# A change to a kernel

A Trainium2 kernel in raw Bass. Each change is traced through the code before it is run; then its result is given, and at the end why.

## The inputs

From the reference program:

~~~python
D_MODEL = 2048
BATCH = 1
SEQ = 256
DEPTH = 2
N_MIXERS = 2
N_DN_LAYERS = (DEPTH + 1) // 2
N_S5_LAYERS = DEPTH // 2
DN_K_HEADS = 16
DN_V_HEADS = 32
DN_HEAD_DIM = 128
DN_KEY_DIM = DN_K_HEADS * DN_HEAD_DIM
DN_VAL_DIM = DN_V_HEADS * DN_HEAD_DIM
DN_CONV_DIM = 2 * DN_KEY_DIM + DN_VAL_DIM
DN_CONV_K = 5
DN_CHUNK = 64
DN_IN_DIM = DN_CONV_DIM + DN_VAL_DIM + 4 * DN_V_HEADS
S5_GROUP = 16
S5_GROUPS = D_MODEL // S5_GROUP
S5_STATE = 64
S5_DT_MIN = 1e-3
S5_DT_MAX = 1e-1
FFN_HIDDEN = -(-8 * D_MODEL // (3 * 256)) * 256
RMS_EPS = 1e-6
kernel_name = "hybrid_deltanet_s5_encoder"
_drawn_inputs = setup_inputs
def setup_inputs(seed: int = 0) -> dict:
    key = jax.random.key(seed)
    ks = iter(jax.random.split(key, 40))
    nrm = lambda shape, s: jax.random.normal(next(ks), shape, jnp.float32) * s
    gain = lambda shape: 1.0 + nrm(shape, 0.05)
    D, F = D_MODEL, FFN_HIDDEN
    G, P, Q = S5_GROUPS, S5_STATE, S5_GROUP
    nd, ns = N_DN_LAYERS, N_S5_LAYERS
    return {
        "x": nrm((BATCH, SEQ, D), 1.0),
        "c": nrm((BATCH, D), 1.0),
        "mod_w": nrm((DEPTH, D, 6 * D), D ** -0.5),
        "mod_b": nrm((DEPTH, 6 * D), 0.01),
        "norm_pre_mix": gain((DEPTH, D)),
        "norm_post_mix": gain((DEPTH, D)),
        "norm_pre_ffn": gain((DEPTH, D)),
        "norm_post_ffn": gain((DEPTH, D)),
        "dn_w_in": nrm((nd, D, DN_IN_DIM), D ** -0.5),
        "dn_conv_w": nrm((nd, DN_CONV_K, DN_CONV_DIM), DN_CONV_K ** -0.5),
        "dn_a_log": jnp.log(jax.random.uniform(next(ks), (nd, 2, DN_V_HEADS), jnp.float32, 1.0, 16.0)),
        "dn_dt_bias": 1.0 + nrm((nd, 2, DN_V_HEADS), 0.1),
        "dn_norm_w": gain((nd, DN_HEAD_DIM)),
        "dn_w_out": nrm((nd, DN_VAL_DIM, D), DN_VAL_DIM ** -0.5),
        "s5_w_in": nrm((ns, D, D), D ** -0.5),
        "s5_lam_re": -0.5 * jnp.exp(nrm((ns, 2, G, P), 0.05)),
        "s5_lam_im": math.pi * jnp.arange(P, dtype=jnp.float32) + nrm((ns, 2, G, P), 0.05),
        "s5_log_step": jax.random.uniform(next(ks), (ns, 2, G), jnp.float32,
                                          math.log(S5_DT_MIN), math.log(S5_DT_MAX)),
        "s5_b_re": nrm((ns, 2, G, P, Q), (2 * Q) ** -0.5),
        "s5_b_im": nrm((ns, 2, G, P, Q), (2 * Q) ** -0.5),
        "s5_c_re": nrm((ns, 2, G, Q, P), (2 * P) ** -0.5),
        "s5_c_im": nrm((ns, 2, G, Q, P), (2 * P) ** -0.5),
        "s5_d": nrm((ns, D), 1.0),
        "s5_w_glu": nrm((ns, D, D), D ** -0.5),
        "s5_w_out": nrm((ns, D, D), D ** -0.5),
        "ffn_w_gate": nrm((DEPTH, D, F), D ** -0.5),
        "ffn_w_up": nrm((DEPTH, D, F), D ** -0.5),
        "ffn_w_down": nrm((DEPTH, F, D), F ** -0.5),
    }
def setup_inputs(seed=0):
    import zlib
    import numpy as np
    out = dict(_drawn_inputs(seed))
    spreads = {}
    factors = {'dn_dt_bias': 62.168,
     's5_lam_re': 200.0,
     'dn_a_log': 8.0,
     's5_lam_im': 28.664,
     's5_log_step': 38.072,
     's5_b_re': 38.264,
     's5_b_im': 38.4,
     's5_c_re': 38.632,
     's5_c_im': 38.16}
    for name, (base, spread) in spreads.items():
        noise = np.random.default_rng([zlib.crc32(name.encode()), seed]).standard_normal(out[name].shape)
        drawn = base * np.exp(spread * noise) if base else spread * noise
        out[name] = __import__('jax').numpy.asarray(drawn.astype(out[name].dtype))
    for name, factor in factors.items():
        out[name] = (out[name] * factor).astype(out[name].dtype)
    return out
~~~

## The kernel

This version passes the check below. Parts that the changes do not touch are left out, as marked.

~~~python
import math
from contextlib import ExitStack
import concourse.bass as bass
from concourse import mybir
ALU = mybir.AluOpType
ACT = mybir.ActivationFunctionType
F32 = mybir.dt.float32
F32R = mybir.dt.float32r
I32 = mybir.dt.int32
AX_X = mybir.AxisListType.X
ds = bass.ds
P = 128
# ... lines 13 to 15 left out
TILE = 2048
# ... lines 17 to 23 left out
class Chain:
    def __init__(self, eng, sem):
        self.eng, self.sem, self.n, self.off = eng, sem, 0, 0
    def link(self, ins):
# ... lines 28 to 33 stand in the diff
        assert self.n - self.start == per, (self.n - self.start, per)
        self.n, self.off = self.start + per * trips, 0
def trunk(nc, a, out):
    T, D = a["x"].shape[1], a["x"].shape[2]
    KT = D // P
    NT = T // P
    FT = a["ffn_w_gate"].shape[2] // P
    VH = a["dn_a_log"].shape[2]
    KH = VH // 2
    DV = VH * P
    QOFF, KOFF, VOFF, ZOFF, ABOFF = 0, KH * P, 2 * KH * P, 2 * KH * P + DV, 2 * KH * P + 2 * DV
    CK = a["dn_conv_w"].shape[1]
    PAD = CK // 2
    G, PS, Q = a["s5_b_re"].shape[2:5]
    GP = G // 2
    NJ = G * Q // P
# ... lines 50 to 53 left out
    with ctx:
        def sb(name, cols, dt=F32):
            return ctx.enter_context(nc.sbuf_tensor(name, [P, cols], dt))[:, :]
        def sem(name):
            return ctx.enter_context(nc.semaphore(name))
        def dram(name, shape):
            return nc.dram_tensor(name, shape, F32).ap()
        raw = sb("raw", RAW * TILE).rearrange("p (s n) -> p s n", s=RAW)
        whi = sb("whi", 2 * TILE, F32R).rearrange("p (s n) -> p s n", s=2)
        wlo = sb("wlo", 2 * TILE, F32R).rearrange("p (s n) -> p s n", s=2)
        hhi = sb("hhi", KT * T, F32R).rearrange("p (k t) -> p k t", k=KT)
        hlo = sb("hlo", KT * T, F32R).rearrange("p (k t) -> p k t", k=KT)
        shi = sb("shi", 2 * T, F32R).rearrange("p (s t) -> p s t", s=2)
        slo = sb("slo", 2 * T, F32R).rearrange("p (s t) -> p s t", s=2)
        ident = sb("ident", P)
        ones = sb("ones", P)
        normc = sb("normc", 128)
        modb = sb("modb", 192).rearrange("p (l n) -> p l n", l=2)
        modc = sb("modc", 192).rearrange("p (l n) -> p l n", l=2)
# ... lines 73 to 79 stand in the diff
        convw = sb("convw", 320).rearrange("p (j t) -> p j t", j=CK)
        convh = sb("convh", 20).rearrange("p (t j) -> p t j", t=4)
        mkq = sb("mkq", 512).rearrange("p (d m i) -> p d m i", d=2, m=2)
        m1 = sb("m1", 256).rearrange("p (d i) -> p d i", d=2)
        mlv = sb("mlv", 2 * LV * 64).rearrange("p (l d n) -> p l d n", l=LV, d=2)
        junk = sb("junk", 512)
        ps = ctx.enter_context(nc.psum_tensor("ps", [P, 8, 512], F32))[:, :, :]
        A = ctx.enter_context(nc.sbuf_tensor("arena", [P, ARENA], F32))[:, :]
        taken = [0]
        def region(at, n):
            assert at + n <= ARENA, at + n
            taken[0] = at + n
            return A[:, at:at + n]
# ... lines 93 to 97 left out
        yact = region(14336, 1024)
# ... lines 99 to 114 left out
        cbuf = region(26112, 1040).rearrange("p (t n) -> p t n", t=4)
        QSs = four(A[:, 18432:18944], 4)
        Osb = four(A[:, 18944:19456], 4)
# ... lines 118 to 126 stand in the diff
        fth = region(21504, 1024).rearrange("p (s n) -> p s n", s=2)
        ftt = region(22528, 1024).rearrange("p (s n) -> p s n", s=2)
        xbuf = region(0, 4096).rearrange("p (c n) -> p c n", c=2)
        xn = region(4096, 4096).rearrange("p (c n) -> p c n", c=2)
# ... lines 131 to 134 left out
        cnat = region(12288, 4096).rearrange("p (r d j s) -> p r d j s", r=2, d=2, j=NJ)
# ... lines 136 to 156 left out
        more = region(23552, 2 * TILE).rearrange("p (s n) -> p s n", s=2)
        ring4 = [raw[:, 0, :], raw[:, 1, :], more[:, 0, :], more[:, 1, :]]
# ... lines 159 to 164 stand in the diff
        hi_ready = sem("hi_ready")
        w_used = sem("w_used")
        acts = sem("act_chain")
        dves = sem("dve_chain")
# ... lines 169 to 171 left out
        params_T = sem("params_T")
        params_ready = sem("params_ready")
# ... lines 174 to 182 stand in the diff
        x_new = sem("x_new")
        ss_x = sem("ss_x")
# ... lines 185 to 190 stand in the diff
        ab_dve = sem("ab_dve")
        gT_ps = sem("gT_ps")
        rows_stored = sem("rows_stored")
        tbl_ready = sem("tbl_ready")
        cbuf_ready = sem("cbuf_ready")
# ... lines 196 to 238 left out
        oT_ready = sem("oT_ready")
# ... lines 240 to 264 left out
        ysum_ready = sem("ysum_ready")
# ... lines 266 to 293 left out
        def load(sp, n0, i, per, j, src, view=None):
# ... lines 295 to 308 left out
        def landed(eng, n0, i, per, j):
            ring, base, sems = (RAW, 0, raw_landed) if n0 < n_dout else (RAW4, n_dout, ring_landed)
            eng.wait_ge(sems[(n0 - base + j) % ring], i * (per // ring * 16) + 16 * ((n0 - base + j) // ring + 1))
# ... lines 312 to 317 left out
        def split_lo(dve, n0, npr, j, m0, mpr, jm, i):
            dve.wait_ge(hi_ready, i * mpr + (m0 + jm + 1))
            dve.tensor_tensor(wlo[:, (m0 + jm) % 2, :], slot(n0, j),
                              whi[:, (m0 + jm) % 2, :].bitcast(F32), ALU.subtract).then_inc(raw_used, 1)
# ... lines 322 to 367 left out
        def bc(v, n):
            return v.unsqueeze(2).to_broadcast([P, v.shape[1], n])
        def rep(v, n):
            return v.unsqueeze(1).to_broadcast([P, n, v.shape[1]])
        def norm_col(which, layer):
            at = (which * 2 + layer) * KT
            return normc[:, at:at + KT]
        SUB = [dict(layer=s // 2, pre=0 if s % 2 == 0 else 2, post=1 if s % 2 == 0 else 3,
                    sh=0 if s % 2 == 0 else 3, sc=1 if s % 2 == 0 else 4, gt=2 if s % 2 == 0 else 5)
               for s in range(4)]
        gwrow_of = [gwrow_mix, gwrow_ffn, gwrow_mix, gwrow_ffn]
        def mod_cols(layer, chunk):
# ... lines 380 to 386 stand in the diff
        def _(sp):
            rows = pin
            sp.dma_start(xbuf, a["x"][0].rearrange("(c p) n -> p c n", p=P)).then_inc(x_landed, 16)
# ... lines 390 to 403 left out
            for d in range(2):
                r = 64 * d + 32
                sp.dma_start(small[r:r + 32, 0:1], a["dn_a_log"][0, d, :].rearrange("(h o) -> h o", o=1)).then_inc(params_in, 16)
                sp.dma_start(small[r:r + 32, 1:2], a["dn_dt_bias"][0, d, :].rearrange("(h o) -> h o", o=1)).then_inc(params_in, 16)
# ... lines 408 to 423 left out
            with sp.Fori(0, KH) as h:
                head_tiles(h)
            def load_x(s):
                src = a["x"][0] if s == 0 else x_dram[s - 1]
                sp.wait_ge(w_used, post_m[s])
                if s > 0:
# ... lines 430 to 436 stand in the diff
                wg, wu = a["ffn_w_gate"][layer], a["ffn_w_up"][layer]
                lm, lp = loops
# ... lines 439 to 463 left out
            sp.wait_ge(oT_ready, KH)
# ... lines 465 to 477 left out
            sp.wait_ge(h_ready, 3)
# ... lines 479 to 490 left out
            sp.wait_ge(ysum_ready, NJ + 1)
# ... lines 492 to 514 left out
        def run(eng, trips, body):
            if trips == 1:
                body(0)
            else:
                with eng.Fori(0, trips) as i:
                    body(i)
        @block.tensor
        def _(pe):
            def finish_mod(f):
                layer, chunks, acc = FINALS[f]
                pe.wait_ge(raw_used, mod_ends[f])
                for n in range(len(chunks)):
                    for k in range(KT):
# ... lines 528 to 538 stand in the diff
                    for c in range(NT):
                        mm = pe.transpose(ps[:, k // 2, (k % 2) * T + c * P:(k % 2) * T + (c + 1) * P],
                                          xn[:, c, k * P:(k + 1) * P], ident)
                    if k % 2:
                        mm.then_inc(xnT_ps, 1)
# ... lines 544 to 551 left out
            def half_tile(h, k, prev):
# ... lines 553 to 556 left out
                if j < 2:
                    if k == 0 and prev:
                        pe.wait_ge(cbuf_ready, h * 2 - 1)
                    mm = fm_block(pe, ps[:, QK_BANK, j * T:(j + 1) * T], s, half * 8 * P, P, 8, 8 * half,
                                  half == 0, half == 1)
                elif j < 4:
                    if k == 4 and prev:
                        pe.wait_ge(cbuf_ready, h * 2)
# ... lines 565 to 577 left out
            def core(h, nxt):
# ... lines 579 to 703 left out
            pe.wait_ge(mod_ready, 1)
            pre_norm(0)
            pe.wait_ge(h_ready, 1)
            split_ready(pe, n_ab, 1, 0, m_ab, 1, 0, 0)
            fm_block(pe, ps[:, 4, 0:T], m_ab % 2, 0, P, KT, 0, True, True).then_inc(w_used, 1)
            pe.wait_ge(ab_dve, 3)
            for n in range(4):
                src = abw[:, 1 if n < 2 else 2, (n % 2) * P:(n % 2 + 1) * P]
                mm = pe.transpose(ps[:, 5, n * P:(n + 1) * P], src, ident)
            mm.then_inc(gT_ps, 1)
            pe.wait_ge(tbl_ready, 1)
            for k in range(12):
# ... lines 716 to 741 stand in the diff
            pe.wait_ge(h_ready, 3)
            square(n_sin, m_sin, 0)
            pe.wait_ge(s5_dve, 1)
            for n in range(4):
                mm = pe.transpose(ps[:, 2, n * P:(n + 1) * P], s5w[:, S5OUT[n], :], ident)
# ... lines 747 to 768 left out
            def y(j, q):
                g, d = q // 2, q % 2
                if q == 0:
                    pe.wait_ge(cj_ready, j + 2)
                    pe.wait_ge(ysum_ready, j + 1)
# ... lines 774 to 783 left out
            def s5_tile(j, more):
# ... lines 785 to 790 left out
                if more:
                    bu(j + 1, 0)
                y(j, 7)
                if more:
# ... lines 795 to 798 left out
            bu(0, 1, True)
# ... lines 800 to 816 stand in the diff
        @block.gpsimd
        def _(pool):
            ch = Chain(pool, pools)
            def select(view, pattern, base, cm, op=ALU.is_ge, fill=0.0):
                ch.link(pool.affine_select(out=view, in_=view, compare_op=op, fill=fill, base=base,
                                           pattern=pattern, channel_multiplier=cm))
            pool.sem_inc(psin_ready, 4)
            pool.memset(small, 0.0).then_inc(consts_ready, 1)
            ch.link(pool.memset(ones, 1.0))
            ch.link(pool.memset(ident, 0.0))
# ... lines 827 to 839 left out
            ch.link(pool.memset(mlv, -1.0))
# ... lines 841 to 848 left out
            for d in range(2):
                pool.dma_start(g_rows[d * VH:(d + 1) * VH, :], abw[64 * d + 32:64 * d + 64, 1, :]).then_inc(rows_stored, 16)
                pool.dma_start(b_rows[d * VH:(d + 1) * VH, :], abw[64 * d:64 * d + 32, 2, :]).then_inc(rows_stored, 16)
            pool.wait_ge(mod_ps, 1)
            pool.memset(macc, 0.0).then_inc(macc_zero, 1)
            pool.wait_ge(rows_stored, 64)
            def core(h, later):
                if later:
                    pool.wait_ge(oss_ready, h + 1)
                    pool.wait_ge(og_ready, h)
                    pool.wait_ge(oT_ps, h)
                for d in range(2):
                    for dst, src in ((grow, g_rows), (brow, b_rows)):
                        pool.dma_start(dst[:, 4 * d:4 * d + 4, :].rearrange("p (v c) i -> p v (c i)", v=2),
                                       src[ds(h * 2 + d * VH, 2), :].partition_broadcast(P)).then_inc(rows_landed, 16)
                if later:
                    pool.wait_ge(tt_ps, h * (2 * LV))
                for d in range(2):
                    pool.wait_ge(e_ready, h * 2 + (d + 1))
                    pool.wait_ge(rows_landed, h * 64 + 64)
                    pool.tensor_tensor(Bm[:, 4 * d:4 * d + 4, :], eD[:, d * 512:(d + 1) * 512].rearrange("p (u i) -> p u i", u=4),
                                       brow[:, 4 * d:4 * d + 4, :], ALU.mult).then_inc(eb_ready, 1)
                for d in range(2):
                    pool.wait_ge(km_ready, h + 1)
                    for v in range(2):
                        mm = pool.tensor_tensor(Aqk[:, 4 * d + 2 * v:4 * d + 2 * v + 2, :], km[:, d, 1, :, :],
                                                eD[:, d * 512 + v * 256:d * 512 + (v + 1) * 256].rearrange("p (u i) -> p u i", u=2),
                                                ALU.mult)
                    mm.then_inc(aqk_ready, 1)
            core(0, False)
            with pool.Fori(0, KH - 1) as h:
# ... lines 880 to 886 stand in the diff
            pool.memset(macc4[:, 0:2, :], 0.0).then_inc(macc_zero, 1)
            pool.wait_ge(s5_ready, 1)
            ch.link(pool.memset(gmask, 0.0))
            for sgn in range(2):
                for e in range(2):
                    v = gmask[64 * e:64 * e + 64, sgn, :].rearrange("p (g e c) -> p g e c", g=4, e=2)[:, :, e, :]
                    ch.link(pool.memset(v, 1.0 if sgn == 0 else -1.0))
            ch.link(pool.iota(iota, pattern=[[1, T]], base=0, channel_multiplier=0,
# ... lines 895 to 911 left out
            def s5_tile(j, more):
# ... lines 913 to 918 left out
                for q in range(8):
# ... lines 920 to 925 left out
                    if q == 3 and more:
                        operands(j + 1)
            operands(0)
# ... lines 929 to 934 stand in the diff
            IDT = ACT.Identity
            def post(s):
                act.wait_ge(w_used, post_m[s])
                for n in range(8):
# ... lines 939 to 958 stand in the diff
                        for j in range(4):
# ... lines 960 to 963 left out
            def gate_tanh_of(q, r, m_done):
                act.wait_ge(w_used, m_done)
                act.wait_ge(hid_ready, q + 1)
                act.activation(fth[:, r, :], ps[:, r, :], ACT.Tanh, scale=0.5).then_inc(gate_tanh, 1)
            def gateup(n0, m0, q0, lm, lp):
# ... lines 969 to 978 left out
                with act.Fori(0, lp) as i:
# ... lines 980 to 986 stand in the diff
                    act.activation(cbuf[:, :, edge], ones[:, 0:4 * PAD].rearrange("p (t n) -> p t n", t=4), IDT,
                                   scale=0.0)
                act.activation(cbuf[:, 0:2, PAD:PAD + T], ps[:, QK_BANK, :].rearrange("p (t n) -> p t n", t=2),
                               IDT).then_inc(cbuf_ready, 1)
# ... lines 991 to 996 stand in the diff
                act.activation(eD, yact, ACT.Tanh, scale=0.5).then_inc(silu_tanh, 1)
                act.wait_ge(w_used, h * 6 + (m_head + 6))
                act.activation(zth.rearrange("p u i -> p (u i)"), ps[:, Z_BANK, :], ACT.Tanh, scale=0.5).then_inc(z_tanh, 1)
                nxt(3)
                act.wait_ge(tok_ps, h + 1)
                act.wait_ge(oss_ready, h + 1)
                for u in range(4):
                    m = act.activation(junk[:, u * P:(u + 1) * P], ps[:, TT[0], u * P:(u + 1) * P], ACT.Square,
                                       accum_out=small[:, 32 + u:33 + u])
                m.then_inc(ss_ready, 1)
                nxt(4)
                act.wait_ge(qkT_ps, h + 1)
                act.activation(qkT.rearrange("p u i -> p (u i)"), ps[:, XY[0], :], IDT).then_inc(qkT_ready, 1)
# ... lines 1010 to 1013 left out
                for d in range(2):
                    for v in range(2):
# ... lines 1016 to 1021 stand in the diff
                                   IDT).then_inc(t0_ready, 1)
                for l in range(LV):
                    for d in range(2):
# ... lines 1025 to 1033 stand in the diff
                    act.activation(Vn[:, 4 * d:4 * d + 4, :].rearrange("p (v c) i -> p v c i", v=2)[:, :, d, :],
                                   ps[:, XY[d], 0:256].rearrange("p (v i) -> p v i", v=2), IDT).then_inc(u0_ready, 1)
                for d in range(2):
                    act.wait_ge(ks_ps, h * 4 + (2 * d + 2))
                    for v in range(2):
                        u = 4 * d + 2 * v + 1 - d
                        m = act.activation(QSs[:, 2 * v + 1 - d, :], ps[:, TT[d], 256 + v * P:256 + (v + 1) * P], IDT,
                                           scale=cols[:, 3, u:u + 1])
                    m.then_inc(qs_ready, 1)
                for d in range(2):
                    act.wait_ge(v1_ps, h * 2 + (d + 1))
                    act.activation(Vn[:, 4 * d:4 * d + 4, :].rearrange("p (v c) i -> p v c i", v=2)[:, :, 1 - d, :],
                                   ps[:, XY[d], 0:256].rearrange("p (v i) -> p v i", v=2), IDT).then_inc(v1_ready, 1)
                act.wait_ge(o_ready, h + 1)
                act.wait_ge(ss_ready, h + 1)
# ... lines 1049 to 1054 stand in the diff
            act.sem_inc(fm_done, 2)
            act.sem_inc(oss_ready, 1)
            act.sem_inc(bT_ready, 1)
            act.wait_ge(params_ready, 1)
            ch.link(act.activation(cond, misc[:, 0:KT], ACT.Tanh, scale=0.5))
            act.wait_ge(mod_ready, 1)
# ... lines 1061 to 1063 left out
            act.activation(abw[:, 2, :], abw[:, 1, :], ACT.Tanh, scale=0.5)
            ch.link(act.activation(abw[:, 3, :], abw[:, 0, :], ACT.Abs))
            act.activation(small[:, 2:3], small[:, 0:1], ACT.Exp)
            act.activation(abw[:, 3, :], abw[:, 3, :], ACT.Exp, scale=-1.0).then_inc(ab_act, 1)
# ... lines 1068 to 1070 left out
            act.activation(tbl[:, 3, :, :], tbl[:, 0, :, :], ACT.Exp).then_inc(ab_act, 1)
            for j in range(6):
# ... lines 1073 to 1082 stand in the diff
            gateup(n_gu0, m_gu0, 0, LOOPM, 3)
            act.wait_ge(hid_ready, 2 + FT // 2)
            stream(n_dn0, m_dn0, FT, LOOPM, hid)
            post(1)
            pre_norm(2)
            def square(n0, m0, q0, evacuate):
                def pair(i, r, after):
                    split_hi(act, n0, 4, 2 * r + 1, m0, 4, 2 * r + 1, i)
                    if after:
                        split_hi(act, n0, 4, 2 * after[1], m0, 4, 2 * after[1], after[0])
# ... lines 1093 to 1101 left out
            square(n_sin, m_sin, 0, lambda i, r: act.activation(
                uT[:, ds(i * 4 + 2 * r, 2), :], ps[:, r, :].rearrange("p (b t) -> p b t", b=2), IDT).then_inc(fm_done, 1))
            act.wait_ge(s5_dve_a, 1)
            act.activation(s5w[:, 5, :], s5w[:, 3, :], ACT.Tanh, scale=0.5).then_inc(s5_act_a, 1)
            act.wait_ge(s5_dve_a, 2)
            act.activation(s5w[:, 9, :], s5w[:, 8, :], ACT.Sin, scale=TWO_PI)
            act.activation(s5w[:, 10, :], s5w[:, 8, :], ACT.Sin, scale=TWO_PI / 2).then_inc(s5_act_a, 1)
            def bu_operands(j):
# ... lines 1110 to 1112 left out
                act.activation(uj, uT[:, ds(j, 1), :].rearrange("p o t -> p (o t)"), IDT).then_inc(bT_ready, 1)
            def s5_tile(j, more):
                for q in range(8):
# ... lines 1116 to 1123 left out
                    act.activation(t[:, 0, :], angabs[:, q % 2, :], ACT.Sin, scale=-TWO_PI,
                                   bias=small[:, 60:61]).then_inc(trig_ready, 1)
# ... lines 1126 to 1131 left out
            act.wait_ge(ysum_ready, NJ + 1)
            for half in range(2):
                act.activation(ysb[:, 8 * half:8 * half + 8, :], ysb[:, 8 * half:8 * half + 8, :], ACT.Gelu).then_inc(gelu_done, 1)
            for half in range(2):
                act.wait_ge(gelu_done, half + 1)
                act.activation(hhi[:, 8 * half:8 * half + 8, :], ysb[:, 8 * half:8 * half + 8, :], IDT).then_inc(h_hi, 1)
            def glu_out(i, r):
                act.activation(fth[:, r, :], ps[:, r, :], ACT.Tanh, scale=0.5).then_inc(glu_tanh, 1)
# ... lines 1140 to 1147 left out
            post(3)
        @block.vector
        def _(dve):
            ch = Chain(dve, dves)
            link = ch.link
            tt, ts, stt = dve.tensor_tensor, dve.tensor_scalar, dve.scalar_tensor_tensor
            def finish_mod(f):
                layer, chunks, _ = FINALS[f]
                dve.wait_ge(mod_ps, f + 1)
                lo, n = chunks[0] * KT, len(chunks) * KT
# ... lines 1158 to 1185 stand in the diff
                    op0=ALU.add, op1=ALU.mult)
                dve.wait_ge(ss_x, s + 1)
# ... lines 1188 to 1199 stand in the diff
                    def body(i):
                        for j in range(4):
# ... lines 1202 to 1240 left out
            def load_convw(h):
                for t, first in ((0, 0), (1, KH)):
                    dve.tensor_copy(convh[:, t, :], convw[:, :, ds(h + first, 1)].rearrange("p j o -> p (j o)"))
                link(dve.tensor_copy(convh[:, 2:4, :].rearrange("p t j -> p j t"), convw[:, :, ds(h * 2 + 2 * KH, 2)]))
# ... lines 1245 to 1261 stand in the diff
                dve.wait_ge(silu_tanh, h + 1)
                dve.wait_ge(conv_done, h + 1)
                stt(out=yact, in0=eD, scalar=1.0, in1=yact, op0=ALU.add, op1=ALU.mult).then_inc(act_done, 1)
                dve.wait_ge(z_tanh, h + 1)
                zview = lambda v: v.rearrange("p (c v i) -> p v c i", c=2, v=2)
                for v in range(2):
                    m = stt(out=zg[:, 2 * v:2 * v + 2, :], in0=zth.rearrange("p (c v) i -> p v c i", v=2)[:, v],
                            scalar=1.0, in1=zview(ps[:, Z_BANK, :])[:, v], op0=ALU.add, op1=ALU.mult)
                m.then_inc(zg_ready, 1)
                nxt(3)
# ... lines 1272 to 1293 left out
                for d in range(2):
# ... lines 1295 to 1300 left out
                    tt(Sm[:, 4 * d:4 * d + 4, :], Sm[:, 4 * d:4 * d + 4, :], rep(ident, 4), ALU.add).then_inc(s0_ready, 1)
                for l in range(LV):
                    for d in range(2):
                        dve.wait_ge(x_ps, at_level(h, l, d))
                        tt(Xm[:, d, :, :], ps[:, XY[d], 0:256].rearrange("p (u n) -> p u n", u=4),
                           rep(mlv[:, l, d, :], 4), ALU.mult).then_inc(xm_ready, 1)
# ... lines 1307 to 1350 left out
            ts(misc[:, 32:33], misc[:, 32:33], 0.5, None, ALU.mult).then_inc(params_ready, 1)
# ... lines 1352 to 1365 left out
            dve.tensor_copy(abw[:, 1, :], ps[:, 4, 0:T]).then_inc(ab_dve, 1)
            dve.wait_ge(ab_act, 1)
            ts(abw[:, 2, :], abw[:, 2, :], 0.5, 0.5, ALU.mult, ALU.add)
            ts(abw[:, 4, :], abw[:, 3, :], 1.0, None, ALU.add).then_inc(ab_dve, 1)
# ... lines 1370 to 1399 left out
            link(stt(out=tbl[:, 2, :, :], in0=tbl[:, 2, :, :], scalar=-1.0, in1=tbl[:, 3, :, :], op0=ALU.mult, op1=ALU.mult))
            link(ts(tbl[:, 3, :, :], tbl[:, 3, :, :], DK_SCALE, None, ALU.mult))
# ... lines 1402 to 1407 left out
            with dve.Fori(0, KH - 2) as h:
                ch.enter(h, HEAD_LINKS)
# ... lines 1410 to 1431 stand in the diff
                    split_lo(dve, n0, 4, 2 * r + 1, m0, 4, 2 * r + 1, i)
                    if after:
                        split_lo(dve, n0, 4, 2 * after[1], m0, 4, 2 * after[1], after[0])
# ... lines 1435 to 1534 left out
            def s5_tile(j, more):
                for q in range(8):
# ... lines 1537 to 1558 left out
                    tt(pcos[:, q % 2], rep(trig[:, q % 4, 0, :], 2), zst[:, q % 2], ALU.mult).then_inc(pcos_ready, 1)
                if more:
                    column(rr_, 0, j + 1)
                dve.wait_ge(ysum_ready, j + 1)
# ... lines 1563 to 1566 left out
                stt(out=ysb[:, ds(j, 1), :].rearrange("p o t -> p (o t)"), in0=uT[:, ds(j, 1), :].rearrange("p o t -> p (o t)"),
                    scalar=dd, in1=ps[:, 4, 0:T], op0=ALU.mult, op1=ALU.add).then_inc(ysum_ready, 1)
                if more:
# ... lines 1570 to 1576 left out
            with dve.Fori(0, NJ - 1) as j:
                ch.enter(j, S5_LINKS)
# ... lines 1579 to 1585 stand in the diff
                tt(hlo[:, s_, :], ysb[:, s_, :], hhi[:, s_, :].bitcast(F32), ALU.subtract).then_inc(glu_h, 1)
            def glu_out(i, r):
                dve.wait_ge(glu_tanh, i * 2 + (r + 1))
                y = ysb[:, ds(i * 4 + 2 * r, 2), :]
                stt(out=y.rearrange("p b t -> p (b t)"), in0=fth[:, r, :], scalar=1.0,
                    in1=y.rearrange("p b t -> p (b t)"), op0=ALU.add, op1=ALU.mult).then_inc(fm_done, 1)
            dve.wait_ge(gelu_done, 2)
            square(n_glu, m_glu, glu_out)
# ... lines 1594 to 1600 stand in the diff
_INS = ["x", "c", "mod_w", "mod_b", "norm_pre_mix", "norm_post_mix", "norm_pre_ffn", "norm_post_ffn", "dn_w_in",
# ... lines 1602 to 1617 left out
~~~

## The check

Each version is built for the chip and then run in the instruction-level simulator with its race detector on. The run must end, and the outputs must be finite and agree with the reference within bounds. A version can fail by a data race, a semaphore race, a deadlock, NaN or inf, wrong values, a read of memory that it has not written, or a refusal by the build. The simulator fills memory that was never written with NaN and refuses most reads of bytes that still belong to an earlier tile.

## Change 1, to the kernel above

~~~diff
--- before.py
+++ after.py
@@ -28,6 +28,11 @@
         ins.then_inc(self.sem, 1)
         self.n += 1
         self.eng.wait_ge(self.sem, self.off + self.n)
+    def signal(self, ins):
+        ins.then_inc(self.sem, 1)
+        self.n += 1
+    def wait(self, back):
+        self.eng.wait_ge(self.sem, self.off + (self.n - back))
     def enter(self, i, per):
         self.off, self.start = i * per, self.n
     def leave(self, per, trips):
@@ -73,7 +78,7 @@
         misc = sb("misc", 33)
         cond = sb("cond", KT)
         acol = sb("acol", KT)
-        gwcol = sb("gwcol", KT)
+        gwcol = sb("gwcol", 4 * KT).rearrange("p (s k) -> p s k", s=4)
         small = sb("small", 64)
         tbl = sb("tbl", 4 * 128).rearrange("p (k h u) -> p k h u", k=4, h=KH)
         cols = sb("cols", 32).rearrange("p (k u) -> p k u", k=4)
@@ -118,9 +123,8 @@
         zth = four(A[:, 26112:26624], 4)
         zg = four(A[:, 13824:14336], 4)
         abw = region(15360, 2048).rearrange("p (n t) -> p n t", n=8)
-        diag = region(19456, 2048).rearrange("p (g u i) -> p g u i", g=4, u=4)
         ptmp = region(17408, 4096).rearrange("p (c n) -> p c n", c=2)
-        htmp = region(21504, 512).rearrange("p (s t) -> p s t", s=2)
+        hfull = region(17408, 4096).rearrange("p (k t) -> p k t", k=KT)
         hid = region(0, 11264).rearrange("p (k t) -> p k t", k=FT)
         gwrow_ffn = region(11264, 2048)
         macc4 = region(13312, 8192).rearrange("p (c n) -> p c n", c=4)
@@ -159,6 +163,7 @@
         x_dram = [dram(f"x_resid{s}", [T, D]) for s in range(3)]
         g_rows = dram("g_rows", [2 * VH, T])
         b_rows = dram("b_rows", [2 * VH, T])
+        gw_rows = dram("gw_rows", [4, D])
         raw_landed = [sem(f"raw_landed{s}") for s in range(RAW)]
         ring_landed = [sem(f"ring_landed{s}") for s in range(RAW4)]
         raw_used = sem("raw_used")
@@ -174,9 +179,9 @@
         macc_zero = sem("macc_zero")
         mod_ps = sem("mod_ps")
         mod_ready = sem("mod_ready")
-        diag_ready = sem("diag_ready")
-        gw_ps = sem("gw_ps")
-        gw_ready = sem("gw_ready")
+        gw_col = sem("gw_col")
+        gw_stored = sem("gw_stored")
+        gw_landed = sem("gw_landed")
         x_landed = sem("x_landed")
         x_stored = sem("x_stored")
         ss_out = sem("ss_out")
@@ -185,6 +190,8 @@
         rstd_x = sem("rstd_x")
         xn_ready = sem("xn_ready")
         xnT_ps = sem("xnT_ps")
+        h_act = sem("h_act")
+        h_dve = sem("h_dve")
         h_hi = sem("h_hi")
         h_ready = sem("h_ready")
         ab_act = sem("ab_act")
@@ -380,7 +387,7 @@
             return modc[:, layer, chunk * KT:(chunk + 1) * KT]
         FINALS = [(0, [0, 1], macc), (0, [2, 3], macc), (0, [4, 5], macc), (1, [0, 1, 2, 3], macc4),
                   (1, [4, 5], macc4)]
-        H_HI = [0, KT, 2 * KT, 3 * KT + 2]
+        H_HI = [0, 4, 8, 14]
         mod_ends = [n_ab, n_dout, n_gu0, n_dn0, n_sin]
         block = ctx.enter_context(nc.Block())
         @block.sync
@@ -430,7 +437,7 @@
                     sp.wait_ge(x_stored, 16 * s)
                 sp.dma_start(xbuf, src.rearrange("(c p) n -> p c n", p=P)).then_inc(x_landed, 16)
             def store_x(s):
-                sp.wait_ge(x_new, s + 1)
+                sp.wait_ge(x_new, 2 * s + 2)
                 dst = out[0] if s == 3 else x_dram[s]
                 sp.dma_start(dst.rearrange("(c p) n -> p c n", p=P), xbuf).then_inc(x_stored, 16)
             def gateup(n0, layer, loops):
@@ -528,11 +535,6 @@
                         mm = pe.matmul(ps[:, 7, n * KT + k:n * KT + k + 1], acc[:, n, k * P:(k + 1) * P],
                                        ones[:, 0:1], start=True, stop=True)
                 mm.then_inc(mod_ps, 1)
-            def gate_rows(s):
-                for g in range(4):
-                    pe.wait_ge(diag_ready, 4 * s + g + 1)
-                    pe.matmul(ps[:, g, :], ones, diag[:, g, :, :].rearrange("p u i -> p (u i)"),
-                              start=True, stop=True).then_inc(gw_ps, 1)
             def pre_norm(s):
                 pe.wait_ge(xn_ready, 2 * s + 2)
                 for k in range(KT):
@@ -716,26 +718,22 @@
                 half_tile(0, k, False)
             with pe.Fori(0, KH - 1) as h:
                 core(h, lambda k: half_tile(h + 1, k, True))
+            finish_mod(1)
+            pe.wait_ge(mod_ready, 2)
             core(KH - 1, lambda k: None)
             pe.wait_ge(oT_ready, KH)
-            finish_mod(1)
-            gate_rows(0)
-            pe.wait_ge(gw_ready, 4)
-            pe.wait_ge(mod_ready, 2)
             token_major(n_dout, m_dout, VH, LOOPM)
-            pe.wait_ge(x_new, 1)
+            pe.wait_ge(x_new, 2)
             finish_mod(2)
             pe.wait_ge(mod_ready, 3)
             pre_norm(1)
             pe.wait_ge(h_ready, 2)
-            gate_rows(1)
-            pe.wait_ge(gw_ready, 8)
             gateup(n_gu0, m_gu0, 0, LOOPM, 3)
             finish_mod(3)
             pe.wait_ge(mod_ready, 4)
             pe.wait_ge(hid_ready, 2 + FT // 2)
             token_major(n_dn0, m_dn0, FT, LOOPM)
-            pe.wait_ge(x_new, 2)
+            pe.wait_ge(x_new, 4)
             finish_mod(4)
             pe.wait_ge(mod_ready, 5)
             pre_norm(2)
@@ -800,17 +798,13 @@
             with pe.Fori(0, NJ - 1) as j:
                 s5_tile(j, True)
             s5_tile(NJ - 1, False)
-            gate_rows(2)
-            pe.wait_ge(gw_ready, 12)
             pe.wait_ge(glu_h, 2)
             square(n_glu, m_glu, 8)
             pe.wait_ge(fm_done, 2 + 16)
             token_major(n_sout, m_sout, KT, 0)
-            pe.wait_ge(x_new, 3)
+            pe.wait_ge(x_new, 6)
             pre_norm(3)
             pe.wait_ge(h_ready, 4)
-            gate_rows(3)
-            pe.wait_ge(gw_ready, 16)
             gateup(n_gu1, m_gu1, FT // 2, 0, FT // 4)
             pe.wait_ge(hid_ready, 2 + FT)
             token_major(n_dn1, m_dn1, FT, 0)
@@ -880,7 +874,17 @@
                 core(h + 1, True)
             pool.wait_ge(mod_ps, 2)
             pool.memset(macc, 0.0).then_inc(macc_zero, 1)
-            pool.wait_ge(gw_ps, 8)
+            def gate_row(s):
+                pool.wait_ge(gw_col, s + 1)
+                pool.dma_start(gw_rows[s, :].rearrange("(k p) -> p k", p=P), gwcol[:, s, :],
+                               allow_slow_non_contiguous=True).then_inc(gw_stored, 16)
+                pool.wait_ge(gw_stored, 16 * s + 16)
+                pool.dma_start(gwrow_of[s], gw_rows[s:s + 1, :].partition_broadcast(P).rearrange("p o n -> p (o n)"))\
+                    .then_inc(gw_landed, 16)
+            pool.wait_ge(oT_ready, KH)
+            gate_row(0)
+            pool.wait_ge(x_new, 2)
+            gate_row(1)
             pool.wait_ge(mod_ps, 3)
             pool.memset(macc4, 0.0).then_inc(macc_zero, 1)
             pool.wait_ge(mod_ps, 4)
@@ -929,6 +933,10 @@
             with pool.Fori(0, NJ - 1) as j:
                 s5_tile(j, True)
             s5_tile(NJ - 1, False)
+            pool.wait_ge(ysum_ready, NJ + 1)
+            gate_row(2)
+            pool.wait_ge(x_new, 6)
+            gate_row(3)
         @block.scalar
         def _(act):
             ch = Chain(act, acts)
@@ -939,20 +947,27 @@
                     m = act.activation(ptmp[:, n // 4, n % 4 * 512:(n % 4 + 1) * 512], ps[:, n, :], ACT.Square, accum_out=small[:, 8 + n:9 + n])
                 m.then_inc(ss_out, 1)
             def pre_norm(s):
-                act.wait_ge(x_landed, 16) if s == 0 else act.wait_ge(x_new, s)
+                if s == 0:
+                    act.wait_ge(x_landed, 16)
                 for c in range(NT):
+                    if s > 0:
+                        act.wait_ge(x_new, 2 * s - 1 + c)
                     m = act.activation(xn[:, c, :], xbuf[:, c, :], ACT.Square, accum_out=small[:, 24 + c:25 + c])
                 m.then_inc(ss_x, 1)
                 act.wait_ge(rstd_x, s + 1)
-                for c in range(NT):
-                    act.activation(xn[:, c, :], xbuf[:, c, :], IDT, scale=small[:, 28 + c:29 + c]).then_inc(xn_ready, 1)
+                act.activation(xn[:, 0, :], xbuf[:, 0, :], IDT, scale=small[:, 28:29]).then_inc(xn_ready, 1)
                 layer, sh = SUB[s]["layer"], SUB[s]["sh"]
-                for k in range(KT):
-                    if k % 2 == 0:
-                        act.wait_ge(xnT_ps, 8 * s + k // 2 + 1)
-                    act.activation(hhi[:, k, :], ps[:, k // 2, (k % 2) * T:(k % 2 + 1) * T], IDT,
-                                   scale=acol[:, k:k + 1],
-                                   bias=mod_cols(layer, sh)[:, k:k + 1]).then_inc(h_hi, 1)
+                for b in range(0, KT // 2, 2):
+                    act.wait_ge(xnT_ps, 8 * s + b + 1)
+                    for k in (2 * b, 2 * b + 1):
+                        m = act.activation(hfull[:, k, :], ps[:, b, (k % 2) * T:(k % 2 + 1) * T], IDT,
+                                           scale=acol[:, k:k + 1], bias=mod_cols(layer, sh)[:, k:k + 1])
+                m.then_inc(h_act, 1)
+                act.wait_ge(h_act, s + 1)
+                act.wait_ge(h_dve, s + 1)
+                for q in range(4):
+                    k4 = slice(4 * q, 4 * q + 4)
+                    act.activation(hhi[:, k4, :], hfull[:, k4, :], IDT).then_inc(h_hi, 1)
             def stream(n0, m0, kts, lm, src):
                 for nb, mb, kb_, trips, per, first, last in plan(n0, m0, kts, lm):
                     def body(i):
@@ -980,7 +995,7 @@
                     pairs(i, n0 + 16 * lm, 8, m0 + 8 * lm, q0 + 2 * lm)
             def head_hi(h, j):
                 split_hi(act, n_head, PER_HEAD, j, m_head, 6, j, h)
-            def core(h, nxt):
+            def conv_inputs(h):
                 act.wait_ge(w_used, h * 6 + (m_head + 2))
                 act.wait_ge(o_ps, h + 1)
                 for edge in (slice(0, PAD), slice(PAD + T, 2 * PAD + T)):
@@ -991,6 +1006,7 @@
                 act.wait_ge(w_used, h * 6 + (m_head + 4))
                 act.activation(cbuf[:, 2:4, PAD:PAD + T], ps[:, V_BANK, :].rearrange("p (t n) -> p t n", t=2),
                                IDT).then_inc(cbuf_ready, 1)
+            def core(h, nxt, more=True):
                 nxt(1)
                 nxt(2)
                 act.wait_ge(conv_done, h + 1)
@@ -1016,6 +1032,7 @@
                         col = (4 * d + 2 * v + d) * P + (P - 1) * (1 - d)
                         m = act.activation(Kt[:, d, v, :], qkn[:, 2 + d, :], IDT, scale=eD[:, col:col + 1])
                 m.then_inc(ktail_ready, 1)
+                nxt(5)
                 for d in range(2):
                     act.wait_ge(t0_ps, h * 2 + (d + 1))
                     act.activation(Tm[:, 4 * d:4 * d + 4, :].rearrange("p u i -> p (u i)"), ps[:, TT[d], :],
@@ -1025,9 +1042,7 @@
                         act.wait_ge(tt_ps, at_level(h, l, d))
                         act.activation(Sm[:, 4 * d:4 * d + 4, :].rearrange("p u i -> p (u i)"), ps[:, TT[d], :],
                                        IDT).then_inc(s_ready, 1)
-                    if l == 0:
-                        nxt(5)
-                    if l == 3:
+                    if l == 2:
                         nxt(6)
                 for d in range(2):
                     act.wait_ge(u0_ps, h * 2 + (d + 1))
@@ -1049,6 +1064,8 @@
                 for u in range(4):
                     m = act.activation(junk[:, u * P:(u + 1) * P], Osb[:, u, :], ACT.Square, accum_out=small[:, 48 + u:49 + u])
                 m.then_inc(oss_ready, 1)
+                if more:
+                    conv_inputs(h + 1)
                 act.wait_ge(oT_ps, h + 1)
                 act.activation(oT[:, ds(h * 2, 2), :], ps[:, TT[0], :].rearrange("p (v t) -> p v t", v=2), IDT,
                                scale=misc[:, 32:33]).then_inc(oT_ready, 1)
@@ -1073,10 +1090,11 @@
                 head_hi(0, j)
             head_hi(1, 0)
             act.wait_ge(rows_stored, 64)
+            conv_inputs(0)
             with act.Fori(0, KH - 2) as h:
                 core(h, lambda j: head_hi(h + 1, j) if j < 6 else head_hi(h + 2, 0))
             core(KH - 2, lambda j: head_hi(KH - 1, j) if j < 6 else None)
-            core(KH - 1, lambda j: None)
+            core(KH - 1, lambda j: None, False)
             stream(n_dout, m_dout, VH, LOOPM, oT)
             post(0)
             pre_norm(1)
@@ -1158,28 +1176,23 @@
                 m = tt(modc[:, layer, lo:lo + n], ps[:, 7, 0:n], modb[:, layer, lo:lo + n], ALU.add)
                 m.then_inc(mod_ready, 1)
                 dve.wait_ge(mod_ready, f + 1)
-            def gate_rows(s):
+            def gate_col(s):
                 layer, sub = SUB[s]["layer"], SUB[s]
-                link(tt(gwcol, mod_cols(layer, sub["gt"]), norm_col(sub["post"], layer), ALU.mult))
-                for g in range(4):
-                    tt(diag[:, g, :, :], rep(ident, 4), bc(gwcol[:, 4 * g:4 * g + 4], P), ALU.mult).then_inc(diag_ready, 1)
-                for g in range(4):
-                    dve.wait_ge(gw_ps, 4 * s + g + 1)
-                    dve.tensor_copy(gwrow_of[s][:, 512 * g:512 * (g + 1)], ps[:, g, :]).then_inc(gw_ready, 1)
+                tt(gwcol[:, s, :], mod_cols(layer, sub["gt"]), norm_col(sub["post"], layer), ALU.mult).then_inc(gw_col, 1)
             def post(s, eps):
                 dve.wait_ge(ss_out, s + 1)
                 link(dve.tensor_reduce(small[:, 16:18], small[:, 8:16].rearrange("p (c n) -> p c n", c=2), AX_X, ALU.add))
                 link(ts(small[:, 16:18], small[:, 16:18], 1.0 / D, eps, ALU.mult, ALU.add))
                 newton(ch, dve, small[:, 18:20], small[:, 16:18], small[:, 20:22])
-                dve.wait_ge(gw_ready, 4 * s + 4)
+                dve.wait_ge(gw_landed, 16 * s + 16)
+                dve.wait_ge(x_landed, 16 * (s + 2))
                 for c in range(NT):
                     for n in range(4):
                         m = stt(out=ptmp[:, c, 512 * n:512 * (n + 1)], in0=ps[:, 4 * c + n, :],
                                 scalar=small[:, 18 + c:19 + c], in1=gwrow_of[s][:, 512 * n:512 * (n + 1)],
                                 op0=ALU.mult, op1=ALU.mult)
-                link(m)
-                dve.wait_ge(x_landed, 16 * (s + 2))
-                tt(xbuf, xbuf, ptmp, ALU.add).then_inc(x_new, 1)
+                    link(m)
+                    tt(xbuf[:, c, :], xbuf[:, c, :], ptmp[:, c, :], ALU.add).then_inc(x_new, 1)
             def pre_norm(s):
                 layer, sub = SUB[s]["layer"], SUB[s]
                 stt(out=acol, in0=mod_cols(layer, sub["sc"]), scalar=1.0, in1=norm_col(sub["pre"], layer),
@@ -1188,12 +1201,17 @@
                 link(ts(small[:, 26:28], small[:, 24:26], 1.0 / D, EPS, ALU.mult, ALU.add))
                 newton(ch, dve, small[:, 28:30], small[:, 26:28], small[:, 30:32])
                 dve.sem_inc(rstd_x, 1)
-                for k in range(KT):
-                    t = htmp[:, k % 2, :]
-                    dve.wait_ge(h_hi, H_HI[s] + 2 * (k // 2) + 2)
-                    link(ts(t, ps[:, k // 2, (k % 2) * T:(k % 2 + 1) * T], acol[:, k:k + 1],
-                            mod_cols(layer, sub["sh"])[:, k:k + 1], ALU.mult, ALU.add))
-                    m = tt(hlo[:, k, :], t, hhi[:, k, :].bitcast(F32), ALU.subtract)
+                ts(xn[:, 1, :], xbuf[:, 1, :], small[:, 29:30], None, ALU.mult).then_inc(xn_ready, 1)
+                for b in range(1, KT // 2, 2):
+                    dve.wait_ge(xnT_ps, 8 * s + b + 1)
+                    for k in (2 * b, 2 * b + 1):
+                        m = ts(hfull[:, k, :], ps[:, b, (k % 2) * T:(k % 2 + 1) * T], acol[:, k:k + 1],
+                               mod_cols(layer, sub["sh"])[:, k:k + 1], ALU.mult, ALU.add)
+                m.then_inc(h_dve, 1)
+                for q in range(4):
+                    dve.wait_ge(h_hi, H_HI[s] + q + 1)
+                    k4 = slice(4 * q, 4 * q + 4)
+                    m = tt(hlo[:, k4, :], hfull[:, k4, :], hhi[:, k4, :].bitcast(F32), ALU.subtract)
                 m.then_inc(h_ready, 1)
             def stream(n0, m0, kts, lm, src, acc, mods):
                 for nb, mb, kb_, trips, per, first, last in plan(n0, m0, kts, lm):
@@ -1245,17 +1263,19 @@
             def core(h, nxt, mod):
                 load_convw(h)
                 dve.tensor_copy(cols, tbl[:, :, ds(h, 1), :].rearrange("p k o u -> p k (o u)"))
-                for t in range(4):
-                    if t % 2 == 0:
-                        dve.wait_ge(cbuf_ready, h * 2 + (t // 2 + 1))
-                    y = yact[:, t * T:(t + 1) * T]
-                    link(ts(y, cbuf[:, t, 0:T], convh[:, t, 0:1], None, ALU.mult))
-                    for j in range(1, CK):
-                        m = stt(out=y, in0=cbuf[:, t, j:j + T], scalar=convh[:, t, j:j + 1], in1=y,
-                                op0=ALU.mult, op1=ALU.add)
-                        if j < CK - 1:
-                            link(m)
-                    if t == 1:
+                for t2 in range(2):
+                    dve.wait_ge(cbuf_ready, h * 2 + (t2 + 1))
+                    for j in range(CK):
+                        for t in (2 * t2, 2 * t2 + 1):
+                            y, x = yact[:, t * T:(t + 1) * T], cbuf[:, t, j:j + T]
+                            if j == 0:
+                                m = ts(y, x, convh[:, t, 0:1], None, ALU.mult)
+                            else:
+                                ch.wait(1)
+                                m = stt(out=y, in0=x, scalar=convh[:, t, j:j + 1], in1=y, op0=ALU.mult, op1=ALU.add)
+                            if j < CK - 1:
+                                ch.signal(m)
+                    if t2 == 0:
                         nxt(1)
                 m.then_inc(conv_done, 1)
                 nxt(2)
@@ -1410,22 +1430,24 @@
                 core(h, lambda j: head_lo(h + 1, j) if j < 6 else head_lo(h + 2, 0), lambda j: head_mod(h + 1, j))
                 ch.leave(HEAD_LINKS, KH - 2)
             core(KH - 2, lambda j: head_lo(KH - 1, j) if j < 6 else None, lambda j: head_mod(KH - 1, j))
+            finish_mod(1)
+            gate_col(0)
             core(KH - 1, lambda j: None, lambda j: None)
-            finish_mod(1)
-            gate_rows(0)
             dve.wait_ge(macc_zero, 3)
             stream(n_dout, m_dout, VH, LOOPM, oT, macc, True)
             post(0, EPS)
             finish_mod(2)
+            gate_col(1)
             pre_norm(1)
-            gate_rows(1)
             dve.wait_ge(macc_zero, 4)
             gateup(n_gu0, m_gu0, 0, LOOPM, 3)
             finish_mod(3)
+            gate_col(2)
             dve.wait_ge(macc_zero, 5)
             stream(n_dn0, m_dn0, FT, LOOPM, hid, macc4, True)
             post(1, 4.0 * EPS)
             finish_mod(4)
+            gate_col(3)
             pre_norm(2)
             def square(n0, m0, evacuate):
                 def pair(i, r, after):
@@ -1579,7 +1601,6 @@
                 s5_tile(j, True)
                 ch.leave(S5_LINKS, NJ - 1)
             s5_tile(NJ - 1, False)
-            gate_rows(2)
             for half in range(2):
                 dve.wait_ge(h_hi, H_HI[3] - 2 + half + 1)
                 s_ = slice(8 * half, 8 * half + 8)
@@ -1594,7 +1615,6 @@
             stream(n_sout, m_sout, KT, 0, ysb, None, False)
             post(2, 4.0 * EPS)
             pre_norm(3)
-            gate_rows(3)
             gateup(n_gu1, m_gu1, FT // 2, 0, FT // 4)
             stream(n_dn1, m_dn1, FT, 0, hid, None, False)
             post(3, 4.0 * EPS)
~~~

### Trace

1. Hunks in order.
- `Chain` gains `signal` and `wait(back)`.
- `gwcol` grows from 16 to 64 columns, one slice per `s`.
- `diag` (19456..21504) and `htmp` (21504..22016) go. `hfull` comes at 17408..21504.
- DRAM `gw_rows` [4, D] is new.
- `diag_ready`, `gw_ps`, `gw_ready` go. `gw_col`, `gw_stored`, `gw_landed`, `h_act`, `h_dve` come.
- `H_HI` becomes [0, 4, 8, 14]. `x_new` now counts two per sub-layer.
- PE: `gate_rows` is dropped and `finish_mod(1)` moves before the last head.
- Pool: `pool.wait_ge(gw_ps, 8)` goes. `gate_row(0..3)` does a DRAM round trip into `gwrow_of[s]`.
- ACT: `pre_norm` is split by bank and `hhi` comes from `hfull`. `conv_inputs` is separated and moved to the end of the previous head. `nxt(5)` and `nxt(6)` are earlier.
- DVE: `gate_col`, a per-chunk `post`, odd banks in `pre_norm`, interleaved convolution, moved `finish_mod(1)`.

2. Chain counts. The old convolution linked 1 + 3 times for each of four t, 16 in all. The new one signals for j = 0..3 on two t, twice, again 16, so `HEAD_LINKS` can stand. At t2=0, j=0 leaves n=2. For j=1, t=0, `ch.wait(1)` waits for 1, the first `y`; then n=3 and t=1 waits for 2. For j=4, t=0, n=8 and the wait is 7, the j=3 result of t=0. Each read-after-write has its wait.

3. `x_new`. `post(s)` gives 2s+1 after chunk 0 and 2s+2 after chunk 1. ACT `pre_norm(1)` waits `2 * s - 1 + c` = 1, 2; for s=3 it waits 5, 6. `store_x(s)` waits 2s+2. PE waits 2, 4, 6. These agree. `x_landed` is waited before the first add, so `xbuf` is present.

4. `H_HI`. Each `pre_norm` makes 4 increments: 0, 4, 8, then 12 after s=2. The two GLU ones make 14, and the GLU waits are `H_HI[3] - 2 + half + 1` = 13, 14. `pre_norm(3)` waits 15..18. Consistent.

5. `pre_norm` banks. ACT takes b = 0, 2, 4, 6 and DVE takes b = 1, 3, 5, 7, each after `xnT_ps` reaches 8s+b+1. PE fills a bank completely before its increment, so no two engines share a bank here. The DVE write of `xn[:, 1, :]` follows `dve.wait_ge(ss_x, s + 1)`, hence the ACT squares that write that slice. PE waits `xn_ready` 2s+2, one increment from each engine.

6. Within `hfull`, ACT casts after `h_act` and `h_dve` reach s+1. DVE subtracts after `h_hi`, which carries both. Producers and consumers of the buffer are ordered among themselves.

7. Who else owns columns 17408..21504? `ptmp` has exactly these, and `post(s)` reads them before its `x_new` increments. ACT writes `hfull` only after `xnT_ps`, which follows from both. That pair is closed. `QSs` and `Osb` (18432..19456) belong to the heads, after `pre_norm(0)` and before `post(0)`.

8. `macc4 = region(13312, 8192)` spans 13312..21504. Its slices are c=0 at 13312, c=1 at 15360, c=2 at 17408 and c=3 at 19456, so slices 2 and 3 are exactly `hfull`. The question is when Pool clears it. The new Pool stream is:
- `pool.wait_ge(x_new, 2)`, then `gate_row(1)`: waits `gw_col` 2 and `gw_stored` 32, and issues the `gwrow_ffn` load without waiting for it;
- `pool.wait_ge(mod_ps, 3)`;
- `pool.memset(macc4, 0.0).then_inc(macc_zero, 1)`.

9. When do those conditions hold? `x_new` = 2 is the end of `post(0)`. `mod_ps` = 3 comes from PE `finish_mod(2)`, which precedes PE `pre_norm(1)`. `gw_col` = 2 comes from DVE `gate_col(1)`, right after `finish_mod(2)` and before `pre_norm(1)`. `gw_stored` = 32 is the completion of a small DRAM store. None follows a write or read of `hfull` in `pre_norm(1)`.

10. Is there an edge the other way? ACT `pre_norm(1)` waits on `x_new`, `rstd_x`, `xnT_ps`, `h_act` and `h_dve`; DVE waits on `ss_x`, `xnT_ps` and `h_hi`. None comes from Pool's memset. The wait `dve.wait_ge(macc_zero, 4)` stands after `pre_norm(1)`. PE's path to `xnT_ps` needs `mod_ready` 3 and `xn_ready` 4, again not Pool. DVE `post(0)` waits for `gw_landed` 16, but that concerns row 0, before this memset. So the memset and the `hfull` writes are unordered in both directions.

11. The old code had the edge. `pool.wait_ge(gw_ps, 8)` needed PE `gate_rows(1)`, issued after `h_ready` 2, so the clear followed all of `pre_norm(1)`; moreover `htmp` at 21504 lay outside `macc4`. Both protections are removed. The 8192-column clear can also land over the live `hfull` values and zero them, which would give wrong `hhi` and `hlo`. The overlap of accesses is unordered on every schedule; the wrong values depend on timing.

12. Is `macc4[:, 0:2, :]` later a problem? It covers only 13312..17408, below `hfull`; `pre_norm(2)` does not meet it. The DVE accumulation of chunks 2 and 3 ends before PE `finish_mod(3)`, and `post(1)` writes `ptmp` after that stage, waiting on PE's `w_used` through `ss_out`.

13. Gate-row operands. `gwcol[:, s, :]` is [128, 16], stored to a (k p) view, 4 bytes per descriptor, 2048 elements, issued from Pool. The load waits the store's full increment, as the DMA page asks of dependent transfers. `gw_stored` has one transfer in flight each time. `gwrow_mix`'s address is left out, so its overlap is not judged.

14. Head phase. `conv_inputs(h+1)` waits `o_ps` at h+2. The seed and PE's increment site are left out. `zth` (26112..26624) shares bytes with `cbuf`, but ACT has passed `o_ready` h+1, after DVE's `zg` reads. The earlier `nxt(5)` and the earlier `finish_mod(1)` into bank 7 rest on PE lines that are left out, so neither a deadlock nor a bank clash can be shown.

15. Weighing. Counts, chains, `h_hi` and `x_new` hold. The certain fault is Pool's `macc4` clear against ACT and DVE writes and reads of `hfull` in `pre_norm(1)`, with no semaphore between them. A race detector should report it there; wrong values would be a later consequence. A deadlock in the unprinted head lines is only possible. The forecast is a data race.

Verdict before the run: it fails with a data race (chance of passing: 4 in 100).

### Result

The version failed with a data race.

~~~text
RaceCondition: Single-core race (core 0)
READ(arena) without proper synchronization with prior op WRITE(arena) which is DVE instruction #117, but this READ is only synchronized with DVE instructions through #116.
Prior Instruction I-8066 : DVE TensorScalarPtr wait:S[dve_chain]>=R[DVE_tmp_8063] out=[dt.float32@arena_set+14592:[[27648, 128], [1, 256]]] in=[dt.float32@arena_set+26375:[[27648, 128], [1, 256]], dt.float32@convh_set+8:[[20, 128], [1, 1]], dt.float32@arena_set+14592:[[27648, 128], [1, 256]]] op0=AluOpType.mult reverse0=False op1=AluOpType.add reverse1=False apply_transpose=False is_tensor_scalar_addr=False is_scalar_tensor_tensor=True is_tensor_tensor_scan=False negate_second_output=False  update:S[dve_chain]++1
Current Instruction I-8072 : DVE TensorScalarPtr wait:S[dve_chain]>=R[DVE_tmp_8067] out=[dt.float32@arena_set+14592:[[27648, 128], [1, 256]]] in=[dt.float32@arena_set+26376:[[27648, 128], [1, 256]], dt.float32@convh_set+9:[[20, 128], [1, 1]], dt.float32@arena_set+14592:[[27648, 128], [1, 256]]] op0=AluOpType.mult reverse0=False op1=AluOpType.add reverse1=False apply_transpose=False is_tensor_scalar_addr=False is_scalar_tensor_tensor=True is_tensor_tensor_scan=False negate_second_output=False 
~~~

## Trying a fix

Both instructions update `yact` at 14592, the slice t=1. The prior one reads `cbuf` 26375 and `convh` 8 (j=3); the current one reads 26376 and 9 (j=4). Counting from the first pair, j=3 leaves n=8. At j=4, t=0 waits for 7, correctly. But `if j < CK - 1:` skips its `ch.signal(m)`, so `ch.wait(1)` for t=1 still asks for 7, one short of the j=3 write of t=1. Step 2 missed this; t=3 repeats it. The odd slice of the last tap must wait with back 0. Signalling there would instead change `HEAD_LINKS`. The unordered `macc4` clear of steps 8 to 11 is a separate fault, which this message does not report: Pool must also wait for `h_ready` 2, which follows every `hfull` access of `pre_norm(1)`.

~~~diff
--- before.py
+++ after.py
@@ -887,4 +887,5 @@
             gate_row(1)
             pool.wait_ge(mod_ps, 3)
+            pool.wait_ge(h_ready, 2)
             pool.memset(macc4, 0.0).then_inc(macc_zero, 1)
             pool.wait_ge(mod_ps, 4)
@@ -1272,5 +1273,5 @@
                                 m = ts(y, x, convh[:, t, 0:1], None, ALU.mult)
                             else:
-                                ch.wait(1)
+                                ch.wait(1 if j < CK - 1 else 1 - t % 2)
                                 m = stt(out=y, in0=x, scalar=convh[:, t, j:j + 1], in1=y, op0=ALU.mult, op1=ALU.add)
                             if j < CK - 1:
~~~

The last tap of t=1 and t=3 now waits for the eighth signal of its pair, while the sixteen signals per head stay. The clear of `macc4` now follows the last reads of `hfull`; `pre_norm(1)` needs nothing from that clear, and DVE asks for `macc_zero` 4 only afterwards, so no cycle appears. What remains is risk in left-out lines: the earlier `conv_inputs`, bank 7 in `finish_mod(1)`, and arena neighbours of `hfull` and `gwrow_mix`. A pass is more likely than not. Chance of passing: 66 in 100.

The patched version passed the check.

The pass confirms that the patched version orders the last taps and meets no second failure; it was not run on a chip. The back of 0 cures the reported race, keeping the interleaving and the count. The wait for `h_ready` 2 closes the `macc4` overlap that the printed waits leave open, but no run tested it alone; it gives up clearing `macc4` during `pre_norm(1)`. No other printed place uses `ch.wait`.

## Why change 1 failed

The rule behind the message is that even on one engine, here DVE, a read needs a wait covering the write or an explicit drain between them. The old code linked every tap of a `t` except the last, so each next tap waited for the write before it.

On a chip, the Trainium skill's VectorE page says queue order and DRAIN do not make such a read safe, yet one intervening DVE operation removed the stale read when measured. The even t's last tap stands between, so likely only the checker objects (not run).

The trace in hindsight. The outcome was reached by a wrong cause: the trace blamed `macc4` against `hfull`, and the message names `yact`. Step 2 decided it wrongly: "Each read-after-write has its wait" is false, for it recounted j=4 for t=0 only. Step 15 repeats this where it says that the chains hold, and its place for the report is false, since the head comes first. Steps 8 to 11 describe a separate overlap that the printed waits support and no run shows. Steps 13 and 14 rest partly on left-out lines, and the pass settles no chip question there.

To carry over. When links are replaced by waits a fixed number of signals back, recount the last round, where operations stop signalling, for every interleaved stream and not only the first.
